# A change to a kernel

A Trainium2 kernel in raw Bass. Each change is traced through the code before it is run; then its result is given, and at the end why.

## The inputs

From the reference program:

~~~python
D_MODEL = 1024
BATCH = 1
SEQ = 2048
DEPTH = 1
DEC_BATCH = 8
DEC_SEQ = 4
PAST_LEN = 4096
PAGE_SIZE = 128
HEAD_DIM = 64
A_HEADS = 4
A_KV_HEADS = 2
A_WINDOW = 128
B_HEADS = 6
B_PATTERNS = ((128, 1), (512, 4), (2048, 16))
B_WINDOW_MAX = 2048
C_HEADS = 6
DECAY_LORA = 64
AAA_LORA = 64
GATE_LORA = 128
D_FF = 4 * D_MODEL
Q_BLOCK = 128
RMS_EPS = 1e-5
GN_EPS = 64e-5
A_Q = A_HEADS * HEAD_DIM
A_KV = A_KV_HEADS * HEAD_DIM
B_W = B_HEADS * HEAD_DIM
C_W = C_HEADS * HEAD_DIM
C_PROJ = 3 * C_W + DECAY_LORA + AAA_LORA + GATE_LORA
IN_COLS = A_Q + 2 * A_KV + 3 * B_W + C_PROJ
MIX_W = A_Q + B_W + C_W
IN_SPLITS = (A_Q, A_Q + A_KV, A_Q + 2 * A_KV, A_Q + 2 * A_KV + B_W,
             A_Q + 2 * A_KV + 2 * B_W, A_Q + 2 * A_KV + 3 * B_W)
C_SPLITS = (C_W, 2 * C_W, 3 * C_W, 3 * C_W + DECAY_LORA, 3 * C_W + DECAY_LORA + AAA_LORA)
kernel_name = 'hybrid_swa_sink_dilated_rwkv7_step'
~~~

The reference program's inputs, by name, type and shape:

~~~text
x_prompt: float32 [1, 2048, 1024]
x_sample: float32 [8, 4, 1024]
cache_a_k: float32 [1, 8, 128, 2, 64]
cache_a_v: float32 [1, 8, 128, 2, 64]
cache_b_k: float32 [1, 8, 2048, 6, 64]
cache_b_v: float32 [1, 8, 2048, 6, 64]
state_c_wkv: float32 [1, 8, 6, 64, 64]
state_c_shift: float32 [1, 8, 1408]
norm1_g: float32 [1, 1024]
norm2_g: float32 [1, 1024]
w_in: float32 [1, 1024, 3072]
w_out: float32 [1, 1024, 1024]
a_sink: float32 [1, 4]
c_mu: float32 [1, 1408]
c_w0: float32 [1, 384]
c_w2: float32 [1, 64, 384]
c_a0: float32 [1, 384]
c_a2: float32 [1, 64, 384]
c_g2: float32 [1, 128, 384]
c_k_k: float32 [1, 384]
c_k_a: float32 [1, 384]
c_r_k: float32 [1, 6, 64]
c_ln_w: float32 [1, 384]
c_ln_b: float32 [1, 384]
mlp_up: float32 [1, 1024, 4096]
mlp_down: float32 [1, 4096, 1024]
final_norm_g: float32 [1024]
~~~

## The kernel

This version passes the check below. Parts that the changes do not touch are left out, as marked.

~~~python
from contextlib import ExitStack
import numpy as np
import concourse.bass as bass
from concourse import mybir
F32 = mybir.dt.float32
F32R = mybir.dt.float32r
ACT = mybir.ActivationFunctionType
ALU = mybir.AluOpType
AX = mybir.AxisListType
P = 128
D = 1024
KC = D // P
SEQ, NB, NQ = 2048, 8, 4
NS = NB * NQ
T = SEQ + NS
TG = 416
NG = T // TG
HD = 64
FMB = 20
ZC0 = 9
NV = 512
EPS = 1e-5
class Scope:
    def __init__(self, nc, ctx, outer):
        self.nc, self.ctx, self.outer = nc, ctx, outer
    def sb(self, name, shape, dt=F32):
        return self.ctx.enter_context(self.nc.sbuf_tensor(name, shape, dt))
# ... lines 28 to 34 stand in the diff
        xh = s.sb("p1_xh", [P, KC, T], F32R)
        xl = s.sb("p1_xl", [P, KC, T], F32R)
        rs = s.sb("p1_rs", [P, TG])
        g = s.sb("p1_g", [P, KC])
        on = s.sb("p1_ones", [P, P])
        eps = s.sb("p1_eps", [P, 1])
        wr = s.sb("p1_wr", [P, KC, P])
# ... lines 42 to 44 left out
        with ExitStack() as start:
# ... lines 46 to 49 left out
        bank = [s.ps(f"p1_bank{i}", [P, 512]) for i in range(NG)]
        sbank = s.ps("p1_sum", [P, 512])
        vbank = [s.ps(f"p1_vbank{i}", [P, NV]) for i in range(2)]
        x_in = [s.sem(f"p1_x_in{i}") for i in range(2)]
        consts_in = s.sem("p1_consts_in")
# ... lines 55 to 70 left out
        tiles = [(P * i, P) for i in range(SEQ // P)] + [(SEQ, NS)]
# ... lines 72 to 74 left out
        cols = lambda gi: slice(gi * TG, (gi + 1) * TG)
# ... lines 76 to 78 left out
        block = ctx.enter_context(nc.Block())
        @block.sync
        def _(sp):
            def load_x(gi):
                if gi >= 2:
                    sp.wait_ge(h_low, gi - 1)
                sp.dma_start(xs[gi % 2][:, :, :], xT[:, :, cols(gi)]).then_inc(x_in[gi % 2], 16)
            load_x(0)
            sp.dma_start(on[:, :], ones).then_inc(consts_in, 16)
            sp.dma_start(g[:, :], g1).then_inc(consts_in, 16)
# ... lines 89 to 96 left out
            for n, (b, gi) in enumerate(start_order):
                sp.wait_ge(evac, n + 1)
                sp.dma_start(projT[b, :, cols(gi)], ob[n % NG][:, 0:TG]).then_inc(stored[n % NG], 16)
            sp.wait_ge(w_low, 3)
            sp.dma_start(wr[:, :, :], w_fm[3]).then_inc(w_in, 16)
            with sp.Fori(1, FMB // 2 - 1) as i:
                for j in range(2):
                    for gi in range(NG):
                        sp.wait_ge(evac, (2 * i + j) * NG + gi + 1)
                        sp.dma_start(projT[2 * i + j, :, cols(gi)], ob[gi][:, 0:TG]).then_inc(stored[gi], 16)
# ... lines 107 to 168 left out
        def _(act):
# ... lines 170 to 180 left out
            for gi in range(NG):
# ... lines 182 to 186 left out
                act.activation(rs[:, :], sbank[:, 0:TG], ACT.Sqrt, bias=eps[:, 0:1], scale=1.0 / D).then_inc(rooted, 1)
# ... lines 188 to 190 left out
                act.activation(xh[:, :, cols(gi)], xs[gi % 2][:, :, :], ACT.Copy).then_inc(h_high, 1)
                if gi == 0:
                    high_w(1, 1)
                for _ in (start_steps[gi - 1] if gi else []) + (start_steps[gi] if gi == NG - 1 else []):
# ... lines 195 to 197 left out
                    act.activation(ob[n % NG][:, 0:TG], bank[n % NG][:, 0:TG], ACT.Copy).then_inc(evac, 1)
# ... lines 199 to 201 left out
            def copy_block(i, j, more):
                for gi in range(NG):
                    act.wait_ge(stored[gi], (2 * i + j) * 16)
                    act.wait_ge(block_done, (2 * i + j) * NG + gi + 1)
                    act.activation(ob[gi][:, 0:TG], bank[gi][:, 0:TG], ACT.Copy).then_inc(evac, 1)
                    if gi == 0 and more:
                        high_w(2 * i + j + 1, 1 - j)
                    if gi < VP and not more:
                        act.wait_ge(w_in, (FMB + gi + 1) * 16)
                        act.activation(vpart(wvh, gi), wr[:, :, :].rearrange("p k n -> p (k n)"), ACT.Copy).then_inc(w_high, 1)
# ... lines 212 to 217 left out
        def _(dve):
# ... lines 219 to 223 left out
            dve.wait_ge(consts_in, 32)
            for gi in range(NG):
                dve.wait_ge(rooted, gi + 1)
                dve.reciprocal(rs[:, :], rs[:, :]).then_inc(norm_step, 1)
# ... lines 228 to 250 left out
            for t, (r0, n) in enumerate(tiles):
                dve.wait_ge(v_done, t + 1)
                dve.wait_ge(stored[t % NG], 16 * (FMB + t // NG))
                dve.tensor_copy(ob[t % NG][0:n, :], vbank[t % 2][0:n, :]).then_inc(v_evac, 1)
TQ = SEQ // P
SCALE = HD ** -0.5
A_PAIRS, B_PAIRS = 2, 3
PAIRS = A_PAIRS + B_PAIRS
# ... lines 259 to 343 stand in the diff
            for u in range(PAIRS):
                if u + 2 < PAIRS:
                    load(u + 2)
                sp.wait_ge(o_copied, TQ * (u + 1))
# ... lines 348 to 514 stand in the diff
A_WIN = 128
NKA = A_WIN + NQ + 1
def sample_attention(nc, outer, projT, vtok, kbT, vb, kaT, va, mask_b, mask_a, sink_a, ident, mixT):
    RB, RA = 6 * NQ, 4 * NQ
    NBUF = 3
    with ExitStack() as ctx:
        s = Scope(nc, ctx, outer)
# ... lines 522 to 528 left out
        kc = [s.sb(f"p3_kc{i}", [P, B_PAIRS, NKC]) for i in range(NBUF)]
        vc = [s.sb(f"p3_vc{i}", [P, NTB, 384]) for i in range(NBUF)]
# ... lines 531 to 535 left out
        idt = s.sb("p3_ident", [P, P])
        rw = [s.sb(f"p3_row{i}", [RB, NKB]) for i in range(2)]
        pr = [s.sb(f"p3_prob{i}", [RB, NKB]) for i in range(2)]
        mx = s.sb("p3_mx", [RB, NB, 4])
        st = s.sb("p3_st", [RB, NB, 4])
        pt = [s.sb(f"p3_pt{i}", [P, NTB + 1, RB]) for i in range(2)]
# ... lines 542 to 545 left out
        mo = s.sb("p3_mo", [P, PAIRS, NS])
        sbank = [s.ps(f"p3_s{i}", [P, 512]) for i in range(4)]
        tbank = s.ps("p3_t", [P, NTB + 1, RB])
        obank = s.ps("p3_o", [P, B_PAIRS, 8])
# ... lines 550 to 555 left out
        scored = s.sem("p3_scored")
        masked = s.sem("p3_masked")
        reduced = s.sem("p3_reduced")
        biased = s.sem("p3_biased")
        expd = s.sem("p3_expd")
        inverted = s.sem("p3_inverted")
        normed = s.sem("p3_normed")
        turned = s.sem("p3_turned")
        t_copied = s.sem("p3_t_copied")
        summed = s.sem("p3_summed")
        o_copied = s.sem("p3_o_copied")
# ... lines 567 to 573 left out
        block = ctx.enter_context(nc.Block())
# ... lines 575 to 582 left out
        def _(sp):
            for dst, src in consts:
                sp.dma_start(dst, src).then_inc(c_in, 16)
            for b in range(NB):
                if b == 2:
                    for dst, src in consts_a:
                        sp.dma_start(dst, src).then_inc(a_in, 16)
                if b >= NBUF:
                    sp.wait_ge(summed, b - NBUF + 1)
                sp.dma_start(kc[b % NBUF][:, :, :], kbT[b]).then_inc(cache_in[b % NBUF], 16)
                sp.dma_start(vc[b % NBUF][:, :, :], vb[b]).then_inc(cache_in[b % NBUF], 16)
            sp.wait_ge(o_copied, NB)
            sp.wait_ge(a_copied, 3)
            sp.dma_start(mixT[0:PAIRS, :, SEQ:T].rearrange("u p t -> p u t"), mo[:, :, :]).then_inc(stored, 16)
            sp.wait_ge(stored, 16)
        @block.tensor
        def _(pe):
# ... lines 600 to 654 left out
        def _(act):
            for b in range(NB):
                act.wait_ge(biased, b + 1)
                if b >= 2:
                    act.wait_ge(turned, b - 1)
                act.activation(pr[b % 2][:, :], rw[b % 2][:, :], ACT.Exp, bias=st[:, b, 1:2], scale=SCALE,
                               accum_out=st[:, b, 2:3]).then_inc(expd, 1)
                act.wait_ge(turned, b + 1)
                if b >= 2:
                    act.wait_ge(summed, b - 1)
                act.activation(pt[b % 2][:, 0:NTB, :], tbank[:, 0:NTB, :], ACT.Copy)
                act.activation(pt[b % 2][0:NQ, NTB, :], tbank[0:NQ, NTB, :], ACT.Copy).then_inc(t_copied, 1)
            act.wait_ge(a_step, 3)
            act.activation(ra[:, :, :], ra[:, :, :], ACT.Exp, scale=SCALE).then_inc(a_expd, 1)
# ... lines 669 to 683 left out
            def normalise(b):
                dve.wait_ge(expd, b + 1)
                dve.reciprocal(st[:, b, 3:4], st[:, b, 2:3]).then_inc(inverted, 1)
                dve.wait_ge(inverted, b + 1)
                dve.tensor_scalar(pr[b % 2][:, :], pr[b % 2][:, :], st[:, b, 3:4], None, ALU.mult).then_inc(normed, 1)
            def copy_out(b):
                dve.wait_ge(summed, b + 1)
                for h in range(2):
                    i = dve.tensor_copy(mo[half(h), A_PAIRS:PAIRS, NQ * b:NQ * (b + 1)],
                                        obank[half(h), :, NQ * h:NQ * (h + 1)])
                i.then_inc(o_copied, 1)
            def mask(b):
                dve.wait_ge(scored, b + 1)
                if b >= 2:
                    dve.wait_ge(expd, b - 1)
                for j, (c0, c1) in enumerate(((0, 512), (512, NKB))):
                    dve.tensor_tensor_reduce(rw[b % 2][:, c0:c1], sbank[2 * (b % 2) + j][0:RB, 0:c1 - c0], mb[:, c0:c1],
                                             1.0, -3.0e38, ALU.add, ALU.max, mx[:, b, j:j + 1]).then_inc(masked, 1)
                dve.wait_ge(masked, 2 * b + 2)
                dve.tensor_reduce(st[:, b, 0:1], mx[:, b, 0:2], AX.X, ALU.max).then_inc(reduced, 1)
                dve.wait_ge(reduced, b + 1)
                dve.tensor_scalar(st[:, b, 1:2], st[:, b, 0:1], -SCALE, None, ALU.mult).then_inc(biased, 1)
# ... lines 706 to 740 left out
    far = (i < 1536) & (i % 16 < NQ)
# ... lines 742 to 754 left out
    def __init__(self, sem):
        self.sem, self.number, self.count, self.rehearse = sem, {}, 0, True
# ... lines 757 to 769 left out
def rwkv(nc, outer, tag, sample, src, shift0, state0, cst, wts, mixT, col0, state_out):
    nb, nq = (NB, NQ) if sample else (1, 256)
    W = nb * nq
    C = NS if sample else 64
# ... lines 774 to 779 left out
    parts = [slice(0, C), slice(HD, HD + C)] if sample else [slice(0, P)]
# ... lines 781 to 805 left out
        w2 = s.sb(n_("w2"), [P, 384])
        g2 = s.sb(n_("g2"), [P, 384])
# ... lines 808 to 838 left out
        S = Steps(s.sem(n_("scalar_step")))
# ... lines 840 to 850 left out
        bank = lambda i, n, w: q[i][:, 0:n * w].rearrange("p (u w) -> p u w", u=n)
# ... lines 852 to 1244 left out
                V.done(e.tensor_tensor(S1[:, :, 0, :], S0[:, gc % 2, :, 0, :], bank(4, NP3, HD), ALU.add), ("sum", gc), seg)
# ... lines 1246 to 1349 left out
        for _, steps in walks:
            steps.rehearse, steps.count = False, 0
        block = ctx.enter_context(nc.Block())
# ... lines 1353 to 1376 left out
        def _(pe):
            pe.wait_ge(c_in, 16 * len(consts))
            pe.wait_ge(zeroed, 1)
            tensor_walk(pe)
        @block.scalar
        def _(act):
            act.wait_ge(c_in, 16 * len(consts))
            act.wait_ge(zeroed, 1)
            scalar_walk(act)
        @block.vector
        def _(dve):
            dve.wait_ge(c_in, 16 * len(consts))
            dve.memset(cc[:, 0:1], GN_EPS)
            if not sample:
                dve.memset(z[:, :, 0, 0:1], 0.0)
            dve.tensor_scalar(omka[:, :], par[:, KA:KA + 3], -1.0, 1.0, ALU.mult, ALU.add)
            for p in range(NP3):
                i = dve.tensor_scalar(rko[:, p, :], hones[:, :], pv(RK, p), None, ALU.mult)
            i.then_inc(zeroed, 1)
            dve.wait_ge(zeroed, 1)
            if sample:
                dve.memset(am[:, :, :, :].rearrange("p a b c -> p (a b c)"), 0.0).then_inc(zeroed, 1)
            else:
                dve.memset(S0[:, 0].rearrange("p a b v -> p (a b v)"), 0.0).then_inc(zeroed, 1)
            vector_walk(dve)
        @block.gpsimd
        def _(pool):
            pool.wait_ge(c_in, 16 * len(consts))
            pool_walk(pool)
# ... lines 1406 to 1417 left out
        out[tag + "I"] = tile(i == j, U)
# ... lines 1419 to 1427 left out
    tiles = [(P * i, P) for i in range(SEQ // P)] + [(SEQ, NS)]
# ... lines 1429 to 1435 left out
        idt = s.sb("p5_ident", [P, P])
# ... lines 1437 to 1447 left out
        consts_in = s.sem("p5_consts_in")
# ... lines 1449 to 1459 left out
        inverted = s.sem("p5_inverted")
        scaled = s.sem("p5_scaled")
        turned = s.sem("p5_turned")
# ... lines 1463 to 1465 left out
        block = ctx.enter_context(nc.Block())
# ... lines 1467 to 1502 left out
            def turn(t):
                if t == 0:
                    pe.wait_ge(consts_in, 32)
                n = tiles[t][1]
                pe.wait_ge(scaled, t + 1)
                if t:
                    pe.wait_ge(h_out, t)
                for k in range(KC):
                    tr = pe.transpose(tp[k // 4][:, k % 4, 0:n], xn[t % 2][0:n, k * P:(k + 1) * P], idt[0:n, 0:n])
                tr.then_inc(turned, 1)
# ... lines 1513 to 1572 left out
            def copy_out(t):
                n = tiles[t][1]
                dve.wait_ge(turned, t + 1)
                if t >= 2:
                    dve.wait_ge(h_stored[t % 2], 16 * (t // 2))
                for k in range(KC):
                    c = dve.tensor_scalar(ht[t % 2][:, k, 0:n], tp[k // 4][:, k % 4, 0:n], g[:, k:k + 1], None, ALU.mult)
                c.then_inc(h_out, 1)
# ... lines 1581 to 1596 left out
NSUP = FFB // SUP
# ... lines 1598 to 1605 left out
def mlp_half(nc, outer, tag, c0, groups, tiles, h2T, x2, w_up, w_dn, fg, y_out):
    W = sum(n for _, n in groups)
    ng, nt = len(groups), len(tiles)
    NU, ND = ng, (4 if 2 * nt % 4 == 0 else 3)
    with ExitStack() as ctx:
# ... lines 1611 to 1652 left out
        block = ctx.enter_context(nc.Block())
# ... lines 1654 to 1717 left out
        def _(act):
# ... lines 1719 to 1736 left out
            def body(sup, par=None):
                first = par is None and sup == 0
                last = par is None and sup == NSUP - 1
# ... lines 1740 to 1749 left out
                for j in range(SUP):
                    act.wait_ge(wd_in[j], (sup + 1) * 16)
                    act.activation(wdh[:, j], wdr[:, j], ACT.Copy).then_inc(wd_high, 1)
# ... lines 1753 to 1757 left out
            for a, (t0, n) in enumerate(tiles):
# ... lines 1759 to 1762 left out
                act.activation(for_junk, y[0:n, a, :], ACT.Square, accum_out=st[0:n, 0, a:a + 1]).then_inc(stat_step, 1)
                act.wait_ge(stat_step, 2 * a + 1)
                act.activation(st[0:n, 1, a:a + 1], st[0:n, 0, a:a + 1], ACT.Sqrt,
                               bias=eps[0:n, 0:1], scale=1.0 / D).then_inc(stat_step, 1)
        @block.vector
        def _(dve):
# ... lines 1769 to 1775 left out
            def low_u(sup, j, par, first):
                for g, (g0, n) in enumerate(groups):
# ... lines 1778 to 1782 left out
                    dve.tensor_tensor(sq[:, q, 0:n], r[:, q, 0:n], r[:, q, 0:n], ALU.mult).then_inc(u_sq, 1)
# ... lines 1784 to 1787 left out
            def normalise(a):
                n = tiles[a][1]
                dve.wait_ge(stat_step, 2 * a + 2)
                dve.reciprocal(st[0:n, 2, a:a + 1], st[0:n, 1, a:a + 1]).then_inc(norm_step, 1)
                dve.wait_ge(norm_step, 2 * a + 1)
                ys = y[0:n, a, :]
                dve.scalar_tensor_tensor(out=ys, in0=ys, scalar=st[0:n, 2, a:a + 1], in1=fgb[0:n, :],
                                         op0=ALU.mult, op1=ALU.mult).then_inc(norm_step, 1)
            def add_down(sup, first, last=False):
                if first:
                    dve.wait_ge(y_in, 16 * nt)
                for a, (t0, n) in enumerate(tiles):
                    for h in range(2):
# ... lines 1801 to 1805 left out
                        dve.tensor_tensor(ys, ys, db[b % ND][0:n, :], ALU.add).then_inc(y_added, 1)
                    if last and a >= 2:
                        normalise(a - 2)
            def body(sup, par=None):
                first = par is None and sup == 0
                last = par is None and sup == NSUP - 1
# ... lines 1812 to 1822 left out
            low_up(0, 0)
            for k in range(KC):
                low_h(k)
            dve.wait_ge(fg_in, 16)
            super_loop(dve, body)
            add_down(NSUP - 1, False, last=True)
# ... lines 1829 to 1845 stand in the diff
        out_project(nc, outer, mixT, A["x"], A["w_o"], A["g2"], A["cst_ident"], x2, h2T)
        tiles = [(P * i, P) for i in range(8)]
        mlp_half(nc, outer, "ma", 0, [(0, 512), (512, 512)], tiles, h2T, x2, A["w_up"], A["w_dn"], A["fg"], A["y"])
        mlp_half(nc, outer, "mb", SEQ // 2, [(0, 352), (352, 352), (704, 352)], tiles + [(SEQ // 2, NS)], h2T, x2,
                 A["w_up"], A["w_dn"], A["fg"], A["y"])
def kernel(**inputs):
    import concourse.bacc as bacc
    from concourse.bass_utils import run_bass_kernel_spmd as run
    I = {k: np.asarray(v) for k, v in inputs.items()}
    nc = bacc.Bacc("TRN2", target_bir_lowering=False, num_devices=1)
    arrays, A = {}, {}
    def give(name, a):
        a = np.ascontiguousarray(a)
        arrays[name] = a
        A[name] = nc.dram_tensor(name, a.shape, mybir.dt.from_np(a.dtype), kind="ExternalInput").ap()
    cols = lambda a, n: a.reshape(n, P).T
# ... lines 1862 to 1875 left out
    give("sink_a", np.broadcast_to(np.repeat(I["a_sink"][0], NQ)[:, None, None], (4 * NQ, NB, 1)))
    give("lora", np.concatenate([I["c_w2"][0], I["c_a2"][0]], 0))
    give("c_g2", I["c_g2"][0])
    give("cst_par", np.concatenate([cols(I["c_mu"][0], NZ)] + [cols(I[k][0].reshape(-1), NP3) for k in
                                   ("c_w0", "c_a0", "c_k_k", "c_k_a", "c_ln_w", "c_ln_b", "c_r_k")], 1))
    order = sample_order()
    kb = I["cache_b_k"][0][:, order[:NKC]].reshape(NB, NKC, B_PAIRS, P)
    give("kbT", kb.transpose(0, 3, 2, 1))
    give("vb", I["cache_b_v"][0][:, order[:NKC]].reshape(NB, NTB, P, 384).transpose(0, 2, 1, 3))
    give("kaT", I["cache_a_k"][0].reshape(NB, A_WIN, P).transpose(2, 0, 1))
# ... lines 1886 to 1895 stand in the diff
        A[name] = nc.dram_tensor("out_" + name, shape, F32, kind="ExternalOutput").ap()
    decoder_trunk(nc, A)
    r = run(nc, [arrays], core_ids=[0]).results[0]
    y, projT, vtok = r["out_y"], r["out_projT"], r["out_vtok"]
    def rows(blocks, lo, hi, *shape):
        return np.ascontiguousarray(projT[blocks][:, :, lo:hi].transpose(2, 0, 1)).reshape(*shape)
    def values(c0, c1, lo, hi, *shape):
        return np.ascontiguousarray(vtok[lo:hi, c0:c1]).reshape(*shape)
    def state(a, n):
        return np.ascontiguousarray(a.reshape(2, HD, NP3, n, HD).transpose(3, 2, 0, 4, 1)).reshape(1, n, 6, HD, HD)
# ... lines 1906 to 1914 left out
~~~

## The check

Each version is built for the chip and then run in the instruction-level simulator with its race detector on. The run must end, and the outputs must be finite and agree with the reference within bounds. A version can fail by a data race, a semaphore race, a deadlock, NaN or inf, wrong values, a read of memory that it has not written, or a refusal by the build. The simulator fills memory that was never written with NaN and refuses most reads of bytes that still belong to an earlier tile. The race detector takes semaphore waits and drains, with what follows from them, as order. Queue order serves between TensorE's matmuls and transposes, except in the row-tile case below; on another engine it does not order a compute instruction's write after an earlier compute instruction's read, whatever the distance. It also counts as data races, when nothing orders them, two engines on one PSUM bank and 32-partition quadrant, reads included; two matmuls from different row tiles of one tiling mode into one bank and quadrant; and two Pool instructions in which different Q7 cores both read or both write the same 16 partitions, the cores being counted from each operand's start partition. A wait on an engine's compute instruction covers its earlier compute instructions. Most reads of SBUF or PSUM bytes last written under another tensor's name are refused, padding included.

## Change 1, to the kernel above

~~~diff
--- before.py
+++ after.py
@@ -28,7 +28,19 @@
     def ps(self, name, shape):
         return self.ctx.enter_context(self.nc.psum_tensor(name, shape, F32))
     def sem(self, name):
-        return self.outer.enter_context(self.nc.semaphore(name))
+        handle = self.outer.enter_context(self.nc.semaphore(name))
+        self.outer.held.append(handle)
+        return handle
+class Era(ExitStack):
+    def __init__(self, nc):
+        super().__init__()
+        self.nc, self.held = nc, []
+    def clear(self):
+        with self.nc.Block() as block:
+            @block.sync
+            def _(sp):
+                for handle in self.held:
+                    sp.sem_clear(handle)
 def project(nc, outer, xT, g1, ones, w_fm, w_v, projT, vtok):
     with ExitStack() as ctx:
         s = Scope(nc, ctx, outer)
@@ -259,85 +271,116 @@
 QB = [0, 1, 3, 4, 5]
 KB = [2, 2, 6, 7, 8]
 LAG = 2
-def prompt_attention(nc, outer, projT, vtok, strip_a, strip_b, sinks, ident, mixT):
-    jobs = [(u, t, h) for u in range(PAIRS) for t in range(TQ) for h in range(2)]
-    first_block = lambda u, t: max(0, t - 1) if u < A_PAIRS else 0
-    groups, done_groups = [], []
-    for u, t, h in jobs:
-        b0 = first_block(u, t)
-        groups.append([(b, min(4, t + 1 - b)) for b in range(b0, t + 1, 4)])
-        done_groups.append((done_groups[-1] if done_groups else 0) + len(groups[-1]))
-    before = lambda n: done_groups[n] - len(groups[n])
+NCL = 4
+CQ = P // NCL
+CK = SEQ // NCL
+def prompt_attention(nc, outer, projT, vtok, mask_w, mask_0, sinks, ident, mixT):
+    tiles = [(u, t) for u in range(PAIRS) for t in range(TQ)]
+    NM, NJ = len(tiles), 2 * len(tiles)
+    far = lambda u, t: 0 if u < A_PAIRS else t // NCL + 1
+    near = lambda t: 1 if t == 0 else 2
+    width = lambda u, t: P * (far(u, t) + near(t))
+    banks = []
+    for u, t in tiles:
+        banks.append([(0, far(u, t) * P, width(u, t))] if width(u, t) <= 512 else
+                     [(0, far(u, t) * P, far(u, t) * P), (far(u, t) * P, 0, width(u, t) - far(u, t) * P)])
+    bank_before = [2 * sum(len(b) for b in banks[:m]) for m in range(NM + 1)]
+    groups, group_before = [], [0]
+    for u, t in tiles:
+        f, c = far(u, t), far(u, t) + near(t)
+        chunks = list(range(f, c)) + list(range(f))
+        ng = -(-c // 4)
+        cut = [c * i // ng for i in range(ng + 1)]
+        for h in range(2):
+            groups.append([chunks[a:b] for a, b in zip(cut, cut[1:])])
+            group_before.append(group_before[-1] + ng)
+    by_dve = lambda c: (c + 1) // 2
+    by_act = lambda c: c // 2
     with ExitStack() as ctx:
         s = Scope(nc, ctx, outer)
-        q = [s.sb(f"p2_q{i}", [P, 2, SEQ]) for i in range(2)]
+        qr = s.sb("p2_qr", [P, SEQ])
+        q = [s.sb(f"p2_q{i}", [P, SEQ]) for i in range(2)]
         k = [s.sb(f"p2_k{i}", [P, SEQ]) for i in range(2)]
+        kc = [s.sb(f"p2_kc{i}", [P, SEQ]) for i in range(2)]
         v = [s.sb(f"p2_v{i}", [P, TQ, P]) for i in range(2)]
+        vc = [s.sb(f"p2_vc{i}", [P, NCL, NCL, P]) for i in range(2)]
         mo = [s.sb(f"p2_mo{i}", [P, SEQ]) for i in range(2)]
-        sa = s.sb("p2_strip_a", [P, 2 * P])
-        sbm = s.sb("p2_strip_b", [P, SEQ])
+        mw = s.sb("p2_mask_w", [P, NCL, CK + 2 * P])
+        m0 = s.sb("p2_mask_0", [P, 2 * P])
         idt = s.sb("p2_ident", [P, P])
         sink = s.sb("p2_sink", [P, 4])
         sink8 = s.sb("p2_sink8", [P, 4])
-        row = [s.sb(f"p2_row{i}", [P, SEQ]) for i in range(3)]
-        pt = s.sb("p2_pt", [P, 4, 4, P])
-        mx = s.sb("p2_mx", [P, 2, 4])
-        mr = s.sb("p2_mr", [P, 2])
-        nb = s.sb("p2_nb", [P, 4])
-        den = s.sb("p2_den", [P, 4])
-        sex = s.sb("p2_sex", [P, 4])
-        rec = s.sb("p2_rec", [P, 4])
+        RW, PW = 4, 6
+        row = [s.sb(f"p2_row{i}", [P, 1 + CK + 2 * P]) for i in range(RW)]
+        prob = [s.sb(f"p2_prob{i}", [P, 1 + CK + 2 * P]) for i in range(PW)]
+        NPT = 6
+        pt = s.sb("p2_pt", [P, NPT, 4, P])
+        mx = s.sb("p2_mx", [P, 8, 2])
+        nb = s.sb("p2_nb", [P, 8])
+        den = s.sb("p2_den", [P, 8])
+        rec = s.sb("p2_rec", [P, 8])
         on = s.sb("p2_on", [P, 2, P])
-        sbank = [s.ps(f"p2_s{i}", [P, 512]) for i in range(3)]
+        NSB = 4
+        sbank = [s.ps(f"p2_s{i}", [P, 512]) for i in range(NSB)]
         tbank = [s.ps(f"p2_t{i}", [P, 4, P]) for i in range(2)]
-        obank = [s.ps(f"p2_o{i}", [P, P]) for i in range(2)]
-        xbank = s.ps("p2_x", [P, P])
+        obank = [s.ps(f"p2_o{i}", [P, 2, P]) for i in range(2)]
         consts_in = s.sem("p2_consts_in")
-        q_zeroed = s.sem("p2_q_zeroed")
-        pair_in = [s.sem(f"p2_pair_in{i}") for i in range(2)]
+        q_in = s.sem("p2_q_in")
+        k_in = [s.sem(f"p2_k_in{i}") for i in range(2)]
+        v_in = [s.sem(f"p2_v_in{i}") for i in range(2)]
+        q_sorted = s.sem("p2_q_sorted")
+        k_sorted = s.sem("p2_k_sorted")
         scored = s.sem("p2_scored")
         masked = s.sem("p2_masked")
-        reduced = s.sem("p2_reduced")
+        sunk = s.sem("p2_sunk")
         biased = s.sem("p2_biased")
-        sink_set = s.sem("p2_sink_set")
         expd = s.sem("p2_expd")
         turned = s.sem("p2_turned")
-        t_copied = s.sem("p2_t_copied")
+        v_copied = s.sem("p2_v_copied")
+        s_copied = s.sem("p2_s_copied")
         used = s.sem("p2_used")
-        summed_a = s.sem("p2_summed_a")
         inverted = s.sem("p2_inverted")
         normed = s.sem("p2_normed")
         o_turned = s.sem("p2_o_turned")
         o_copied = s.sem("p2_o_copied")
         m_stored = [s.sem(f"p2_m_stored{i}") for i in range(2)]
-        slots = []
-        for n in range(len(jobs) + LAG):
-            sizes = [len(groups[m]) for m in (n, n - LAG) if 0 <= m < len(jobs)]
-            slots += [(n, i) for i in range(max(sizes))]
         block = ctx.enter_context(nc.Block())
         hp = lambda h: slice(HD * h, HD * (h + 1))
+        cq = lambda g: slice(CQ * g, CQ * (g + 1))
+        first = lambda u: u * TQ
+        kv_dmas = lambda u: (2, 1) if u < A_PAIRS else (1, 1 + NCL)
+        k_value = lambda u: 16 * sum(kv_dmas(w)[0] for w in range(u % 2, u + 1, 2))
+        v_value = lambda u: 16 * sum(kv_dmas(w)[1] for w in range(u % 2, u + 1, 2))
         @block.sync
         def _(sp):
             def load(u):
+                if u:
+                    sp.wait_ge(q_sorted, u)
+                sp.dma_start(qr[:, :], projT[QB[u], :, 0:SEQ]).then_inc(q_in, 16)
                 if u >= 2:
-                    sp.wait_ge(used, done_groups[2 * TQ * (u - 1) - 1])
-                sem = pair_in[u % 2]
-                for h in range(2):
-                    sp.dma_start(q[u % 2][hp(h), h, :], projT[QB[u], hp(h), 0:SEQ]).then_inc(sem, 16)
+                    sp.wait_ge(scored, bank_before[first(u - 1)])
+                    if u - 2 >= A_PAIRS:
+                        sp.wait_ge(k_sorted, u - 1 - A_PAIRS)
                 if u < A_PAIRS:
                     for h in range(2):
-                        sp.dma_start(k[u % 2][hp(h), :], projT[KB[u], hp(u), 0:SEQ]).then_inc(sem, 16)
-                    for h in range(2):
-                        sp.dma_start(v[u % 2][:, :, hp(h)],
-                                     vtok[0:SEQ, hp(u)].rearrange("(t p) c -> p t c", p=P)).then_inc(sem, 16)
+                        sp.dma_start(k[u % 2][hp(h), :], projT[KB[u], hp(u), 0:SEQ]).then_inc(k_in[u % 2], 16)
                 else:
-                    sp.dma_start(k[u % 2][:, :], projT[KB[u], :, 0:SEQ]).then_inc(sem, 16)
-                    c = P * (u - A_PAIRS + 1)
+                    sp.dma_start(k[u % 2][:, :], projT[KB[u], :, 0:SEQ]).then_inc(k_in[u % 2], 16)
+                if u >= 2:
+                    sp.wait_ge(used, group_before[2 * first(u - 1)])
+                if u < A_PAIRS:
+                    sp.dma_start(v[u % 2][:, :, 0:HD],
+                                 vtok[0:SEQ, hp(u)].rearrange("(t p) c -> p t c", p=P)).then_inc(v_in[u % 2], 16)
+                else:
+                    cols = slice(P * (u - A_PAIRS + 1), P * (u - A_PAIRS + 2))
                     sp.dma_start(v[u % 2][:, :, :],
-                                 vtok[0:SEQ, c:c + P].rearrange("(t p) c -> p t c", p=P)).then_inc(sem, 16)
+                                 vtok[0:SEQ, cols].rearrange("(t p) c -> p t c", p=P)).then_inc(v_in[u % 2], 16)
+                    for b in range(NCL):
+                        sp.dma_start(vc[u % 2][:, b, :, :], vtok[b * CK:(b + 1) * CK, cols]
+                                     .rearrange("(c g) d -> c g d", g=NCL)).then_inc(v_in[u % 2], 16)
             load(0)
-            sp.dma_start(sa[:, :], strip_a).then_inc(consts_in, 16)
-            sp.dma_start(sbm[:, :], strip_b).then_inc(consts_in, 16)
+            sp.dma_start(mw[:, :, :], mask_w).then_inc(consts_in, 16)
+            sp.dma_start(m0[:, :], mask_0).then_inc(consts_in, 16)
             sp.dma_start(idt[:, :], ident).then_inc(consts_in, 16)
             sp.dma_start(sink[:, :], sinks).then_inc(consts_in, 16)
             load(1)
@@ -348,167 +391,250 @@
                 sp.dma_start(mixT[u, :, 0:SEQ], mo[u % 2][:, :]).then_inc(m_stored[u % 2], 16)
             sp.wait_ge(m_stored[0], 16 * 3)
             sp.wait_ge(m_stored[1], 16 * 2)
-        n_dma = [6 if u < A_PAIRS else 4 for u in range(PAIRS)]
-        pair_value = [16 * sum(n_dma[w] for w in range(u % 2, u + 1, 2)) for u in range(PAIRS)]
+        @block.gpsimd
+        def _(pool):
+            for u in range(PAIRS):
+                pool.wait_ge(q_in, 16 * (u + 1))
+                if u >= 2:
+                    pool.wait_ge(scored, bank_before[first(u - 1)])
+                pool.tensor_copy(q[u % 2][:, :].rearrange("p (t g i) -> p t g i", g=NCL, i=CQ),
+                                 qr[:, :].rearrange("p (t i g) -> p t g i", g=NCL, i=CQ)).then_inc(q_sorted, 1)
+                if u >= A_PAIRS:
+                    pool.wait_ge(k_in[u % 2], k_value(u))
+                    pool.tensor_copy(kc[u % 2][:, :].rearrange("p (g s) -> p g s", g=NCL),
+                                     k[u % 2][:, :].rearrange("p (s g) -> p g s", g=NCL)).then_inc(k_sorted, 1)
         @block.tensor
         def _(pe):
-            pe.wait_ge(consts_in, 64)
-            pe.wait_ge(q_zeroed, 4)
-            def score(n, i):
-                u, t, h = jobs[n]
-                b, nb_ = groups[n][i]
-                c = before(n) + i
-                if c >= 3:
-                    pe.wait_ge(masked, c - 2)
-                pe.matmul(sbank[c % 3][:, 0:nb_ * P], q[u % 2][:, h, t * P:(t + 1) * P],
-                          k[u % 2][:, b * P:(b + nb_) * P], start=True, stop=True).then_inc(scored, 1)
+            def score(m):
+                u, t = tiles[m]
+                f, nn = far(u, t), near(t)
+                if t == 0:
+                    pe.wait_ge(q_sorted, u + 1)
+                    pe.wait_ge(k_in[u % 2], k_value(u))
+                    if f:
+                        pe.wait_ge(k_sorted, u + 1 - A_PAIRS)
+                c = bank_before[m]
+                split = len(banks[m]) == 2
+                for h in range(2):
+                    b = c + h
+                    if b >= NSB:
+                        pe.wait_ge(masked, b - NSB + 1)
+                    o = 0 if split else f * P
+                    mm = pe.matmul(sbank[b % NSB][:, o:o + nn * P], q[u % 2][hp(h), t * P:(t + 1) * P],
+                                   k[u % 2][hp(h), (t + 1 - nn) * P:(t + 1) * P], start=True, stop=True)
+                    if split or not f:
+                        mm.then_inc(scored, 1)
+                for g in range(NCL if f else 0):
+                    for h in range(2):
+                        b = c + h + (2 if split else 0)
+                        if g == 0 and split:
+                            pe.wait_ge(masked, b - NSB + 1)
+                        mm = pe.matmul(sbank[b % NSB][cq(g), 0:f * P], q[u % 2][hp(h), t * P + CQ * g:t * P + CQ * (g + 1)],
+                                       kc[u % 2][hp(h), g * CK:g * CK + f * P], start=True, stop=True)
+                        if g == NCL - 1:
+                            mm.then_inc(scored, 1)
             def turn(n, i):
-                b, nb_ = groups[n][i]
-                at = before(n) + i
+                at = group_before[n] + i
                 if i == 0:
                     pe.wait_ge(expd, n + 1)
                 if at >= 2:
-                    pe.wait_ge(t_copied, at - 1)
-                c0 = (b - groups[n][0][0]) * P
-                for j in range(nb_):
-                    tr = pe.transpose(tbank[at % 2][:, j, :], row[n % 3][:, c0 + j * P:c0 + (j + 1) * P], idt[:, :])
+                    if at % 2 == 0:
+                        pe.wait_ge(v_copied, by_dve(at - 1))
+                    else:
+                        pe.wait_ge(s_copied, by_act(at - 1))
+                for j, c in enumerate(groups[n][i]):
+                    tr = pe.transpose(tbank[at % 2][:, j, :], prob[n % PW][:, 1 + c * P:1 + (c + 1) * P], idt[:, :])
                 tr.then_inc(turned, 1)
             def times_v(n, i):
-                u, t, h = jobs[n]
-                b, nb_ = groups[n][i]
-                c = before(n) + i
-                if i == 0 and n >= 2:
-                    pe.wait_ge(normed, n - 1)
-                pe.wait_ge(t_copied, c + 1)
-                for j in range(nb_):
-                    mm = pe.matmul(obank[n % 2][:, :], pt[:, c % 4, j, :], v[u % 2][:, b + j, :],
-                                   start=(i == 0 and j == 0), stop=(b + j == t))
+                m, h = divmod(n, 2)
+                u, t = tiles[m]
+                f = far(u, t)
+                at = group_before[n] + i
+                if i == 0 and h == 0:
+                    if m >= 2:
+                        pe.wait_ge(o_copied, m - 1)
+                    if t == 0:
+                        pe.wait_ge(v_in[u % 2], v_value(u))
+                if at % 2 == 0:
+                    pe.wait_ge(v_copied, by_dve(at + 1))
+                else:
+                    pe.wait_ge(s_copied, by_act(at + 1))
+                vh = slice(0, HD) if u < A_PAIRS else hp(h)
+                last = groups[n][-1][-1]
+                for j, c in enumerate(groups[n][i]):
+                    if c >= f:
+                        mm = pe.matmul(obank[m % 2][:, 0, hp(h)], pt[:, at % NPT, j, :], v[u % 2][:, t + 1 - near(t) + c - f, vh],
+                                       start=(c == f), stop=(c == last))
+                    else:
+                        for g in range(NCL):
+                            mm = pe.matmul(obank[m % 2][cq(g), 0, hp(h)], pt[:, at % NPT, j, cq(g)], vc[u % 2][:, c, g, vh],
+                                           start=False, stop=(c == last))
                 mm.then_inc(used, 1)
             def turn_out(m):
                 pe.wait_ge(normed, 2 * m + 2)
-                if m:
-                    pe.wait_ge(o_copied, m)
-                pe.transpose(xbank[:, :], on[:, m % 2, :], idt[:, :]).then_inc(o_turned, 1)
+                pe.transpose(obank[m % 2][:, 1, :], on[:, m % 2, :], idt[:, :]).then_inc(o_turned, 1)
+            pe.wait_ge(consts_in, 64)
             pending = None
-            for n, i in slots:
-                if i == 0 and n < len(jobs) and jobs[n][1:] == (0, 0):
-                    u = jobs[n][0]
-                    pe.wait_ge(pair_in[u % 2], pair_value[u])
-                if n < len(jobs) and i < len(groups[n]):
-                    score(n, i)
-                if 0 <= n - LAG < len(jobs) and i < len(groups[n - LAG]):
-                    turn(n - LAG, i)
-                    if pending:
-                        times_v(*pending)
-                    pending = (n - LAG, i)
-                if i == 0 and n - LAG >= 2 and (n - LAG) % 2 == 0:
-                    turn_out((n - LAG) // 2 - 1)
+            for m in range(NM + LAG):
+                if m < NM:
+                    score(m)
+                if m >= LAG:
+                    for n in (2 * (m - LAG), 2 * (m - LAG) + 1):
+                        for i in range(len(groups[n])):
+                            turn(n, i)
+                            if pending:
+                                times_v(*pending)
+                            pending = (n, i)
+                        if n % 2 == 0 and m > LAG:
+                            turn_out(m - LAG - 1)
             times_v(*pending)
-            turn_out(len(jobs) // 2 - 1)
+            turn_out(NM - 1)
         @block.scalar
         def _(act):
+            def exp(n):
+                u, t = tiles[n // 2]
+                w = width(u, t)
+                act.wait_ge(biased, n + 1)
+                if n >= PW:
+                    act.wait_ge(turned, group_before[n - PW + 1])
+                if n >= 8:
+                    act.wait_ge(inverted, n - 7)
+                lo = 0 if u < A_PAIRS else 1
+                act.activation(prob[n % PW][:, lo:1 + w], row[n % RW][:, lo:1 + w], ACT.Exp, bias=nb[:, n % 8:n % 8 + 1],
+                               scale=SCALE, accum_out=den[:, n % 8:n % 8 + 1]).then_inc(expd, 1)
+            def copy_group(n, i):
+                at = group_before[n] + i
+                if at % 2 == 0:
+                    return
+                act.wait_ge(turned, at + 1)
+                if at >= NPT:
+                    act.wait_ge(used, at - NPT + 1)
+                w = len(groups[n][i])
+                act.activation(pt[:, at % NPT, 0:w, :], tbank[at % 2][:, 0:w, :], ACT.Copy).then_inc(s_copied, 1)
+            def normalise(m):
+                act.wait_ge(inverted, 2 * m + 2)
+                act.wait_ge(used, group_before[2 * m + 2])
+                if m >= 2:
+                    act.wait_ge(o_turned, m - 1)
+                for h in range(2):
+                    n = 2 * m + h
+                    act.activation(on[:, m % 2, hp(h)], obank[m % 2][:, 0, hp(h)], ACT.Copy,
+                                   scale=rec[:, n % 8:n % 8 + 1]).then_inc(normed, 1)
             act.wait_ge(consts_in, 64)
-            for n, (u, t, h) in enumerate(jobs):
-                act.wait_ge(biased, n + 1)
-                if n >= 4:
-                    act.wait_ge(normed, n - 3)
-                w = (t + 1 - groups[n][0][0]) * P
-                ex = act.activation(row[n % 3][:, 0:w], row[n % 3][:, 0:w], ACT.Exp, bias=nb[:, n % 4:n % 4 + 1],
-                                    scale=SCALE, accum_out=den[:, n % 4:n % 4 + 1])
-                ex.then_inc(expd, 1)
-                if u < A_PAIRS:
-                    act.activation(sex[:, n % 4:n % 4 + 1], sink[:, 2 * u + h:2 * u + h + 1], ACT.Exp,
-                                   bias=nb[:, n % 4:n % 4 + 1]).then_inc(sink_set, 1)
-        @block.gpsimd
-        def _(pool):
-            for h in range(2):
-                pool.memset(q[1][hp(1 - h), h, :], 0.0).then_inc(q_zeroed, 1)
+            for m in range(NM + LAG):
+                for h in range(2):
+                    if m < NM:
+                        exp(2 * m + h)
+                    if m >= LAG:
+                        n = 2 * (m - LAG) + h
+                        for i in range(len(groups[n])):
+                            copy_group(n, i)
+                            if h == 0 and i == 0 and m > LAG:
+                                normalise(m - LAG - 1)
+            normalise(NM - 1)
         @block.vector
         def _(dve):
-            for h in range(2):
-                dve.memset(q[0][hp(1 - h), h, :], 0.0).then_inc(q_zeroed, 1)
-            dve.wait_ge(consts_in, 64)
-            dve.tensor_scalar(sink8[:, :], sink[:, :], 1.0 / SCALE, None, ALU.mult).then_inc(reduced, 1)
-            def mask(n, i):
-                u, t, h = jobs[n]
-                b0 = groups[n][0][0]
-                strip = sa if u < A_PAIRS else sbm
-                off = (1 if u < A_PAIRS else TQ - 1) - t
-                if i == 0 and n >= 3:
-                    dve.wait_ge(turned, done_groups[n - 3])
-                b, nb_ = groups[n][i]
-                c = before(n) + i
-                dve.wait_ge(scored, c + 1)
-                dve.tensor_tensor_reduce(row[n % 3][:, (b - b0) * P:(b - b0 + nb_) * P], sbank[c % 3][:, 0:nb_ * P],
-                                         strip[:, (b + off) * P:(b + off + nb_) * P], 1.0, -3.0e38, ALU.add, ALU.max,
-                                         mx[:, n % 2, i:i + 1]).then_inc(masked, 1)
+            def sinks_of(u):
+                for i in range(RW):
+                    n = 2 * first(u) + i
+                    if n >= RW:
+                        dve.wait_ge(expd, n - RW + 1)
+                    z = dve.tensor_copy(row[n % RW][:, 0:1], sink8[:, 2 * u + n % 2:2 * u + n % 2 + 1])
+                z.then_inc(sunk, 1)
+            def mask(m):
+                u, t = tiles[m]
+                c, f, w = bank_before[m], far(u, t), width(u, t)
+                parts = banks[m][::-1]
+                for i, (o, _, ww) in enumerate(parts):
+                    for h in range(2):
+                        n = 2 * m + h
+                        b = c + 2 * i + h
+                        if i == 0 and n >= RW:
+                            dve.wait_ge(expd, n - RW + 1)
+                        dve.wait_ge(scored, b + 1)
+                        if t == 0:
+                            mk = m0[:, 2 * P - w:2 * P]
+                        else:
+                            mk = mw[:, t % NCL, (NCL - f) * P + o:(NCL - f) * P + o + ww]
+                        dve.tensor_tensor_reduce(row[n % RW][:, 1 + o:1 + o + ww], sbank[b % NSB][:, 0:ww], mk,
+                                                 1.0, -3.0e38, ALU.add, ALU.max, mx[:, n % 8, i:i + 1]).then_inc(masked, 1)
             def bias(n):
-                u, t, h = jobs[n]
-                dve.wait_ge(masked, done_groups[n])
-                dve.tensor_reduce(mr[:, n % 2:n % 2 + 1], mx[:, n % 2, 0:len(groups[n])], AX.X, ALU.max).then_inc(reduced, 1)
-                dve.wait_ge(reduced, n + 2)
-                if n >= 4:
-                    dve.wait_ge(expd, n - 3)
-                    if jobs[n - 4][0] < A_PAIRS:
-                        dve.wait_ge(sink_set, n - 3)
+                m, h = divmod(n, 2)
+                u, t = tiles[m]
+                split = len(banks[m]) == 2
+                dve.wait_ge(masked, bank_before[m] + (2 if split else 0) + h + 1)
+                if n >= 8:
+                    dve.wait_ge(expd, n - 7)
                 if u < A_PAIRS:
-                    dve.tensor_scalar(nb[:, n % 4:n % 4 + 1], mr[:, n % 2:n % 2 + 1], sink8[:, 2 * u + h:2 * u + h + 1],
-                                      -SCALE, ALU.max, ALU.mult).then_inc(biased, 1)
+                    other = sink8[:, 2 * u + h:2 * u + h + 1]
+                elif split:
+                    other = mx[:, n % 8, 1:2]
                 else:
-                    dve.tensor_scalar(nb[:, n % 4:n % 4 + 1], mr[:, n % 2:n % 2 + 1], -SCALE, None,
-                                      ALU.mult).then_inc(biased, 1)
+                    other = mx[:, n % 8, 0:1]
+                dve.tensor_scalar(nb[:, n % 8:n % 8 + 1], mx[:, n % 8, 0:1], other, -SCALE,
+                                  ALU.max, ALU.mult).then_inc(biased, 1)
             def copy_group(n, i):
-                b, nb_ = groups[n][i]
-                c = before(n) + i
-                dve.wait_ge(turned, c + 1)
-                if c >= 4:
-                    dve.wait_ge(used, c - 3)
-                dve.tensor_copy(pt[:, c % 4, 0:nb_, :], tbank[c % 2][:, 0:nb_, :]).then_inc(t_copied, 1)
-            def normalise(n):
-                u, t, h = jobs[n]
-                a = n % 4
-                if u < A_PAIRS:
-                    dve.wait_ge(sink_set, n + 1)
-                    dve.wait_ge(expd, n + 1)
-                    dve.tensor_tensor(den[:, a:a + 1], den[:, a:a + 1], sex[:, a:a + 1], ALU.add).then_inc(summed_a, 1)
-                    dve.wait_ge(summed_a, n + 1)
-                dve.reciprocal(rec[:, a:a + 1], den[:, a:a + 1]).then_inc(inverted, 1)
-                dve.wait_ge(inverted, n + 1)
-                dve.wait_ge(used, done_groups[n])
-                m = n // 2
-                if m >= 2:
-                    dve.wait_ge(o_turned, m - 1)
-                dve.tensor_scalar(on[:, m % 2, hp(h)], obank[n % 2][:, hp(h)], rec[:, a:a + 1], None, ALU.mult).then_inc(normed, 1)
+                at = group_before[n] + i
+                if at % 2:
+                    return
+                dve.wait_ge(turned, at + 1)
+                if at >= NPT:
+                    dve.wait_ge(used, at - NPT + 1)
+                w = len(groups[n][i])
+                dve.tensor_copy(pt[:, at % NPT, 0:w, :], tbank[at % 2][:, 0:w, :]).then_inc(v_copied, 1)
+            def invert(n):
+                dve.wait_ge(expd, n + 1)
+                if n >= 8:
+                    dve.wait_ge(normed, n - 7)
+                dve.reciprocal(rec[:, n % 8:n % 8 + 1], den[:, n % 8:n % 8 + 1]).then_inc(inverted, 1)
             def copy_out(m):
-                u, t, _ = jobs[2 * m]
+                u, t = tiles[m]
                 dve.wait_ge(o_turned, m + 1)
                 if t == 0 and u >= 2:
                     dve.wait_ge(m_stored[u % 2], 16 * (u // 2))
-                dve.tensor_copy(mo[u % 2][:, t * P:(t + 1) * P], xbank[:, :]).then_inc(o_copied, 1)
-            for n, i in slots:
-                if n < len(jobs) and i < len(groups[n]):
-                    mask(n, i)
-                    if i == len(groups[n]) - 1:
-                        bias(n)
-                if 0 <= n - LAG < len(jobs) and i < len(groups[n - LAG]):
-                    copy_group(n - LAG, i)
-                if i == 0 and 0 <= n - LAG - 1:
-                    normalise(n - LAG - 1)
-                if i == 0 and n - LAG >= 2 and (n - LAG) % 2 == 0:
-                    copy_out((n - LAG) // 2 - 1)
-            normalise(len(jobs) - 1)
-            copy_out(len(jobs) // 2 - 1)
-def strips():
-    def strip(blocks, offset):
-        dist = np.arange(P)[:, None] + (blocks - 1) * P - np.arange(blocks * P)[None, :]
-        return offset(dist)
-    return strip(2, offset_a).astype(np.float32), strip(TQ, offset_b).astype(np.float32)
+                dve.tensor_copy(mo[u % 2][:, t * P:(t + 1) * P].rearrange("p (i g) -> p g i", g=NCL),
+                                obank[m % 2][:, 1, :].rearrange("p (g i) -> p g i", g=NCL)).then_inc(o_copied, 1)
+            dve.wait_ge(consts_in, 64)
+            dve.tensor_scalar(sink8[:, :], sink[:, :], 1.0 / SCALE, None, ALU.mult).then_inc(sunk, 1)
+            dve.wait_ge(sunk, 1)
+            for m in range(NM + LAG):
+                if m < NM:
+                    u, t = tiles[m]
+                    if t == 0 and u < A_PAIRS:
+                        sinks_of(u)
+                    mask(m)
+                    bias(2 * m)
+                    bias(2 * m + 1)
+                if m >= LAG:
+                    for h in range(2):
+                        n = 2 * (m - LAG) + h
+                        invert(n)
+                        for i in range(len(groups[n])):
+                            copy_group(n, i)
+                        if h == 0 and m > LAG:
+                            copy_out(m - LAG - 1)
+            copy_out(NM - 1)
+def prompt_masks():
+    p = np.arange(P)
+    g, i = p[:, None] // CQ, p[:, None] % CQ
+    col = np.arange(P)[None, :]
+    both = np.arange(2 * P)[None, :]
+    close = offset_a(P + NCL * i + g - both)
+    far = []
+    for r in range(NCL):
+        e = (NCL - 1) * P + CQ * r + i - np.arange(CK)[None, :]
+        far.append(np.concatenate([offset_far(NCL * e), close], 1))
+    first = np.concatenate([offset_far(NCL * (i - col)), close[:, P:]], 1)
+    return np.stack(far, 1).astype(np.float32), first.astype(np.float32)
 def offset_a(dist):
     return np.where((dist >= 0) & (dist <= 128), 0.0, -1e30)
+def offset_count(dist, patterns):
+    count = sum(((dist >= 0) & (dist <= win) & (dist % d == 0)).astype(np.float64) for win, d in patterns)
+    return np.where(count > 0, np.log(np.maximum(count, 1)) / SCALE, -1e30)
 def offset_b(dist):
-    count = sum(((dist >= 0) & (dist <= win) & (dist % d == 0)).astype(np.float64)
-                for win, d in ((128, 1), (512, 4), (2048, 16)))
-    return np.where(count > 0, np.log(np.maximum(count, 1)) / SCALE, -1e30)
+    return offset_count(dist, ((128, 1), (512, 4), (2048, 16)))
+def offset_far(dist):
+    return offset_count(dist, ((512, 4), (2048, 16)))
 NKC = 896
 NKB = NKC + NQ
 NTB = NKC // P
@@ -1829,17 +1955,19 @@
             normalise(nt - 2)
             normalise(nt - 1)
 def decoder_trunk(nc, A):
-    with ExitStack() as outer:
-        mixT = nc.dram_tensor("mixT", (KC, P, T), F32).ap()
-        x2 = nc.dram_tensor("x2", (T, D), F32).ap()
-        h2T = nc.dram_tensor("h2T", (KC, P, T), F32).ap()
-        cst = {k[4:]: v for k, v in A.items() if k.startswith("cst_")}
-        wts = {"w2": A["lora"], "g2": A["c_g2"]}
+    mixT = nc.dram_tensor("mixT", (KC, P, T), F32).ap()
+    x2 = nc.dram_tensor("x2", (T, D), F32).ap()
+    h2T = nc.dram_tensor("h2T", (KC, P, T), F32).ap()
+    cst = {k[4:]: v for k, v in A.items() if k.startswith("cst_")}
+    wts = {"w2": A["lora"], "g2": A["c_g2"]}
+    with Era(nc) as outer:
         project(nc, outer, A["xT"], A["g1"], A["cst_ones"], A["w_fm"], A["w_v"], A["projT"], A["vtok"])
-        prompt_attention(nc, outer, A["projT"], A["vtok"], A["cst_strip_a"], A["cst_strip_b"], A["sinks"],
+        prompt_attention(nc, outer, A["projT"], A["vtok"], A["cst_mask_w"], A["cst_mask_0"], A["sinks"],
                          A["cst_ident"], mixT)
         sample_attention(nc, outer, A["projT"], A["vtok"], A["kbT"], A["vb"], A["kaT"], A["va"], A["cst_mask_b"],
                          A["cst_mask_a"], A["sink_a"], A["cst_ident"], mixT)
+        outer.clear()
+    with Era(nc) as outer:
         zc, mixC = A["projT"][ZC0:FMB], mixT[PAIRS:KC]
         rwkv(nc, outer, "cp", False, zc, None, None, cst, wts, mixC, 0, A["state_p"])
         rwkv(nc, outer, "cs", True, zc, A["shift0"], A["state0"], cst, wts, mixC, SEQ, A["state_s"])
@@ -1886,10 +2014,10 @@
     give("va", I["cache_a_v"][0].reshape(NB, A_WIN, P).transpose(1, 0, 2))
     give("shift0", I["state_c_shift"][0].reshape(NB, NZ, P).transpose(2, 1, 0)[..., None])
     give("state0", I["state_c_wkv"][0].reshape(NB, NP3, 2, HD, HD).transpose(2, 4, 1, 0, 3).reshape(P, NP3, NB, HD))
-    strip_a, strip_b = strips()
+    mask_w, mask_0 = prompt_masks()
     mask_b, mask_a = sample_masks()
     for name, a in dict(rwkv_constants(), ones=np.ones((P, P), np.float32), ident=np.eye(P, dtype=np.float32),
-                        strip_a=strip_a, strip_b=strip_b, mask_b=mask_b, mask_a=mask_a).items():
+                        mask_w=mask_w, mask_0=mask_0, mask_b=mask_b, mask_a=mask_a).items():
         give("cst_" + name, a)
     for name, shape in (("y", (T, D)), ("projT", (FMB, P, T)), ("vtok", (T, NV)), ("state_p", (P, NP3, 1, HD)),
                         ("state_s", (P, NP3, NB, HD))):
~~~

### Trace

1. The hunks in order.
- `Scope.sem` records handles in `outer.held`; new class `Era` with `clear`, which issues `sp.sem_clear` on each handle.
- `prompt_attention` head: new tables `banks`, `bank_before`, `groups`, `group_before`; new SBUF tensors `qr`, `kc`, `vc`, `mw`, `m0`, `prob`; `row` becomes 4 × 769 columns; PSUM becomes 4 `sbank`, 2 `tbank`, 2 `obank` of [P, 2, P], `xbank` removed; new semaphores; `load` rewritten.
- Engine blocks: Pool sorts `q` and `kc`; TensorE scores with K = 64 slices, far scores per class `cq(g)`; ScalarE takes `exp`, odd group copies and `normalise`; VectorE takes `sinks_of`, `mask`, `bias`, `invert`, even copies, `copy_out`; new masks.
- `decoder_trunk`: two eras, `outer.clear()` between them.
- `kernel`: `mask_w`, `mask_0` replace the strips.

2. Space. PSUM: 4 + 2 tensors of 2 KiB and two `obank` of 1 KiB. Whether the two `obank` are placed in separate banks is up to the allocator, which is not printed. SBUF per partition: `qr` 8, `q` 16, `k` 16, `kc` 16, `v` 16, `vc` 16, `mo` 16, `mw` 12, `row` 12, `prob` 18, `pt` 12 KiB, small tensors about 3: near 161 KiB, well under the limit.

3. Tables. For u < 2: far = 0, width 128 at t = 0 and 256 otherwise, one entry in `banks`, so `bank_before[m]` = 2m up to m = 32, and one group per job, `group_before[n]` = n. For u ≥ 2: t = 0 gives width 256, t = 4..7 gives 512, t ≥ 8 gives 640 or 768 and splits over two banks.

4. Score banks. Do the two heads, which are row tiles at partitions 0 and 64, write one bank? `b = c + h`, so h = 0 lands on even banks and h = 1 on odd banks, since `bank_before` is always even. In the unsplit far case the near matmul writes columns `f*P` upward and the far matmuls columns 0 to `f*P` of the same bank from the same rows `hp(h)`. Reuse is held by `pe.wait_ge(masked, b - NSB + 1)`. Each group is a single `start=True, stop=True` matmul, so cleared bits lose no data. One doubt stays: the far matmul at g = 3 has its output at partition 96; the Trainium skill, "TensorE: Matmul & The Clock Gate", lists 0/32/64/96 as tile positions.

5. `obank` accumulation. The first chunk is near (`chunks = list(range(f, c)) + list(range(f))`), `start=(c == f)` covers all 128 partitions and the far matmuls add at `cq(g)`. The head-1 `start` clears head-0 bits only after head 0 is complete in TensorE order. `turn_out(m-LAG-1)` comes after `times_v` of job 2(m-LAG)-1, issued as `pending` behind the first `turn` of the even job, and waits `normed` ≥ 2m+2. `copy_out` waits `o_turned`, and `times_v` reuse waits `o_copied, m - 1`. ScalarE, TensorE and VectorE thus take turns on one `obank`.

6. The sink column. For u < 2, `lo = 0`, so `exp(n)` reads `row[n % RW][:, 0:1 + w]`. Column 0 is written in `sinks_of`: `z = dve.tensor_copy(row[n % RW][:, 0:1], sink8[...])`, with `z.then_inc(sunk, 1)`. The only printed wait on `sunk` is `dve.wait_ge(sunk, 1)`, met by the `sink8` instruction. Is the ScalarE read ordered? `exp` waits `biased, n + 1`, incremented by a later VectorE instruction, and a wait on an engine's compute instruction covers its earlier compute instructions. That read is closed by `act.wait_ge(biased, n + 1)`. For u = 1, n = 32..35, the writes wait `expd` ≥ 29..32, covering the last readers of rows 0..3. VectorE position: `sinks_of(1)` stands at m = 16, after `bias(30)` and `bias(31)`. Can `expd` reach 32? ScalarE at m = 15 runs exp(30), `copy_group(26)` (even, skipped), `normalise(12)` needing `inverted` ≥ 26 and `used` ≥ 26, then exp(31). `invert(25)` and `copy_group(24)` ran on VectorE at m = 14; group 25 is copied by ScalarE at m = 14; `times_v(25)` follows `turn(26)` at TensorE m = 15, which needs `expd` ≥ 27 and `v_copied` ≥ by_dve(25) = 13, the copy of group 24. All are available, so no cycle forms here.

7. `mx`, `nb`, `den`, `rec` rings of 8. `mx[:, n % 8]` is rewritten by `mask` of job n+8 after `bias(n)` read it on the same engine. Order: `mask` waits `expd, n+8-RW+1`, and that exp waited `biased` ≥ n+5, which covers `bias(n)`. `nb` waits `expd, n - 7`; `den` waits `inverted, n - 7`; `rec` waits `normed, n - 7`. `bias` reads `mx` after `masked` ≥ c + h + 1, or c + 2 + h + 1 when split, the index of the last part for head h.

8. Is there a cycle in steady state? VectorE at m: `mask(m)` waits exp(2m-4+h), done at ScalarE m-2. Then `copy_out(m-3)` waits `turn_out(m-3)`, which waits `normalise(m-3)` at ScalarE m, after exp(2m), which needs `bias(2m)`, already issued. `normalise(m-3)` needs `used` of job 2(m-3)+1, issued after the first `turn` of job 2(m-2). With two groups per job (width > 512): TensorE runs both groups of the even job before `turn_out`; ScalarE runs `normalise` after group i = 0, then copies i = 1. With ng = 2, `at` parity: group 0 even goes to VectorE, group 1 to ScalarE, provided `group_before` is even, which holds as jobs come in pairs. `times_v(n, 0)` needs the VectorE copy, issued before `copy_out`. `exp` waiting `turned` for job n-6 is far behind. Nothing blocks.

9. The loads. `load(u + 2)` stands before `sp.wait_ge(o_copied, TQ * (u + 1))`. `load(2)` waits `q_sorted` ≥ 2, `scored` ≥ 32, `used` ≥ 32, all from pair 0 and the Pool copy for u = 1. `q_in` has one DMA in flight because of the `q_sorted` wait. `load(1)` waits `q_sorted` ≥ 1, after the constants. `load(4)` waits `k_sorted` ≥ 1 before overwriting `k[0]`. Pool's write of `kc[u % 2]` follows its wait on `scored`. `v_value`: u = 2 gives 16·(1+5) = 96, u = 3 gives 96, u = 4 gives 176. `k_value`: 32, 32, 48, 48, 64. For u < 2 only `v[:, :, 0:HD]` is written and `vh = slice(0, HD)` is read. `m_stored` store at u = 0 precedes `load(3)`, and `copy_out` of u = 2 waits 16. The Pool copies all start at partition 0, so the cores keep their own partitions.

10. Values. Sorted query partition p = 32g + i is token 128t + 4i + g. Far key column s of class g is token 4s + g; distance is 4(32t + i - s). With f = t//4 + 1, the mask column is (4-f)·128 + s, and e = 384 + 32r + i - (4-f)·128 - s = 128(f-1) + 32r + i - s = 32t + i - s, which matches. Near keys carry count 1 within 128, far keys the count of the two dilated patterns; the weights add to the old count. At t = 0, B reads all 256 columns of `m0` and A the last 128. `vc[:, b, g]` holds token 512b + 4c + g. `copy_out` undoes the sort. The sink term is exp(SCALE·sink8 + nb), as before.

11. `outer.clear()` runs in its own `Block` on the sync engine. Whether block boundaries order the clears against the last waits of other engines and the reuse in `rwkv` is decided by the builder and is not printed; the phases communicate through DRAM across such boundaries. The Trainium skill does not say.

12. Weighing. No certain fault was found. The riskiest new access is the ScalarE read of `row[:, 0:1]`, closed by `act.wait_ge(biased, n + 1)`; possible faults are shared placement of the `obank` pair, mixed tile shapes in one bank, and the clear's ordering. The version is expected to pass.

Verdict before the run: it passes the check (chance of passing: 62 in 100).

### Result

The version passed the check. It also gave the right result on a Trainium2 chip.

## Why change 1 passed

A near version failed with a data race:

~~~text
PsumBankConflict: PSUM bank conflict (core 0): PE WRITE(p2_o) and the earlier Activation READ(p2_o) both use PSUM bank 6, partitions 0-31, and nothing orders them: the earlier instruction is Activation instruction #147 and engine PE is only synchronized with Activation instructions through #146.
Prior Instruction I-5317 : ACT Activation wait:S[p2_used]>=1 out=[dt.float32@p2_on_set:[[256, 128], [1, 64]]] in=[dt.float32@p2_o_set:[[256, 128], [1, 64]], 0, dt.float32@p2_rec_set:[[8, 128], [1, 1]], 0] func=ActivationFunctionType.Copy  update:S[p2_normed]++1
[cut]
~~~

From that version to this one (the hunks that bear on the fault; 2 others are left out):

~~~diff
--- before.py
+++ after.py
@@ -324,6 +324,5 @@
         sbank = [s.ps(f"p2_s{i}", [P, 512]) for i in range(NSB)]
         tbank = [s.ps(f"p2_t{i}", [P, 4, P]) for i in range(2)]
-        obank = s.ps("p2_o", [P, 4, HD])
-        xbank = s.ps("p2_x", [P, P])
+        obank = [s.ps(f"p2_o{i}", [P, 2, P]) for i in range(2)]
         consts_in = s.sem("p2_consts_in")
         q_in = s.sem("p2_q_in")
@@ -452,8 +451,8 @@
                 f = far(u, t)
                 at = group_before[n] + i
-                if i == 0:
-                    if n >= 4:
-                        pe.wait_ge(normed, n - 3)
-                    if h == 0 and t == 0:
+                if i == 0 and h == 0:
+                    if m >= 2:
+                        pe.wait_ge(o_copied, m - 1)
+                    if t == 0:
                         pe.wait_ge(v_in[u % 2], v_value(u))
                 if at % 2 == 0:
@@ -465,16 +464,14 @@
                 for j, c in enumerate(groups[n][i]):
                     if c >= f:
-                        mm = pe.matmul(obank[:, n % 4, :], pt[:, at % NPT, j, :], v[u % 2][:, t + 1 - near(t) + c - f, vh],
+                        mm = pe.matmul(obank[m % 2][:, 0, hp(h)], pt[:, at % NPT, j, :], v[u % 2][:, t + 1 - near(t) + c - f, vh],
                                        start=(c == f), stop=(c == last))
                     else:
                         for g in range(NCL):
-                            mm = pe.matmul(obank[cq(g), n % 4, :], pt[:, at % NPT, j, cq(g)], vc[u % 2][:, c, g, vh],
+                            mm = pe.matmul(obank[m % 2][cq(g), 0, hp(h)], pt[:, at % NPT, j, cq(g)], vc[u % 2][:, c, g, vh],
                                            start=False, stop=(c == last))
                 mm.then_inc(used, 1)
             def turn_out(m):
                 pe.wait_ge(normed, 2 * m + 2)
-                if m:
-                    pe.wait_ge(o_copied, m)
-                pe.transpose(xbank[:, :], on[:, m % 2, :], idt[:, :]).then_inc(o_turned, 1)
+                pe.transpose(obank[m % 2][:, 1, :], on[:, m % 2, :], idt[:, :]).then_inc(o_turned, 1)
             pe.wait_ge(consts_in, 64)
             pending = None
@@ -515,12 +512,13 @@
                 w = len(groups[n][i])
                 act.activation(pt[:, at % NPT, 0:w, :], tbank[at % 2][:, 0:w, :], ACT.Copy).then_inc(s_copied, 1)
-            def normalise(n):
-                m, h = divmod(n, 2)
-                act.wait_ge(inverted, n + 1)
-                act.wait_ge(used, group_before[n + 1])
+            def normalise(m):
+                act.wait_ge(inverted, 2 * m + 2)
+                act.wait_ge(used, group_before[2 * m + 2])
                 if m >= 2:
                     act.wait_ge(o_turned, m - 1)
-                act.activation(on[:, m % 2, hp(h)], obank[:, n % 4, :], ACT.Copy,
-                               scale=rec[:, n % 8:n % 8 + 1]).then_inc(normed, 1)
+                for h in range(2):
+                    n = 2 * m + h
+                    act.activation(on[:, m % 2, hp(h)], obank[m % 2][:, 0, hp(h)], ACT.Copy,
+                                   scale=rec[:, n % 8:n % 8 + 1]).then_inc(normed, 1)
             act.wait_ge(consts_in, 64)
             for m in range(NM + LAG):
~~~

The tightest place is the output accumulator. The near version had one tensor, `obank = s.ps("p2_o", [P, 4, HD])`: four 256-byte slots in one bank. `normalise(n)` waited only for its own job's `used`, so ScalarE read slot 0 (I-5317, `p2_used>=1`) while TensorE wrote that bank, likely slot 1 for job 1; that write waited for `normed` only when `n >= 4`. The message reports this unordered pair on bank 6. The Trainium skill, "PSUM — Partial Sum Buffer", agrees: two engines on one bank and quadrant collide even at disjoint columns.

Here both heads of tile m share `obank[m % 2]`, and the engines take turns. ScalarE reads after `act.wait_ge(used, group_before[2 * m + 2])`, which covers both heads. The transpose into `[:, 1, :]` waits `normed, 2 * m + 2`, `copy_out` waits `o_turned, m + 1`, and tile m's first matmul waits `o_copied, m - 1`, the copy of tile m - 2. TensorE's matmuls for tile m + 1, the first group of which is unordered against that ScalarE read where a job has two groups, go to the other tensor. The placement is not printed, but the race-checked pass shows that the two 1 KiB tensors do not share a bank. The chip run also gave the right result.

The trace in hindsight. Step 5 decided it, with the chain `normed`, `o_turned`, `o_copied`; it left out the wait the near version lacked for head 0, `used, group_before[2 * m + 2]`, which step 8 names. Steps 2 and 11 rested on unprinted builder behaviour. The pass settles bank placement of the `obank` pair, the output at partition 96, mixed tile shapes in one bank and the ordering of `outer.clear()`; none of these faults is present.

To carry over. When several results are packed into one PSUM tensor, check that the reading engine's wait covers every TensorE write into that bank, not only into its own columns, and that the next write waits for the last reader of the bank.
